# A change to a kernel

A Trainium2 kernel in raw Bass. Each change is traced through the code before it is run; then its result is given, and at the end why.

## The inputs

From the reference program:

~~~python
D_MODEL = 1024
BATCH = 1
SEQ = 256
DEPTH = 2
DEC_BATCH = 1
DEC_SEQ = 512
PAST_LEN = 128
N_MIXERS = 2
D_FF = 2816
FFN_RESIDUAL_WEIGHT = 0.5
CONV_WIDTH = 31
CONV_HALF = CONV_WIDTH // 2
N_HEADS = 8
QK_NOPE_DIM = 128
QK_ROPE_DIM = 64
V_HEAD_DIM = 128
Q_LORA_RANK = 384
KV_LORA_RANK = 256
ROPE_THETA = 10000.0
Q_BLOCK = 128
NORM_EPS = 1e-6
kernel_name = 'hybrid_conformer_mla_encoder'
_drawn_inputs = setup_inputs
def setup_inputs(seed: int = 0) -> dict:
    key = jax.random.key(seed)
    ks = iter(jax.random.split(key, 64))
    def w(shape, fan_in):
        return jax.random.normal(next(ks), shape, jnp.float32) * fan_in ** -0.5
    def g(n):
        return 1.0 + 0.01 * jax.random.normal(next(ks), (n,), jnp.float32)
    def b(n):
        return 0.01 * jax.random.normal(next(ks), (n,), jnp.float32)
    p = {}
    p['x_prompt'] = jax.random.normal(next(ks), (BATCH, SEQ, D_MODEL), jnp.float32)
    p['x_sample'] = jax.random.normal(next(ks), (DEC_BATCH, DEC_SEQ, D_MODEL), jnp.float32)
    def add_ffn(prefix):
        p[prefix + '_pre_g'] = g(D_MODEL)
        p[prefix + '_w_gate'] = w((D_MODEL, D_FF), D_MODEL)
        p[prefix + '_w_up'] = w((D_MODEL, D_FF), D_MODEL)
        p[prefix + '_w_down'] = w((D_FF, D_MODEL), D_FF)
        p[prefix + '_post_g'] = g(D_MODEL)
    add_ffn('l0_ffn1')
    p['l0_mix_pre_g'] = g(D_MODEL)
    p['l0_conv_w_pw1'] = w((D_MODEL, 2 * D_MODEL), D_MODEL)
    p['l0_conv_b_pw1'] = b(2 * D_MODEL)
    p['l0_conv_w_dw'] = w((CONV_WIDTH, D_MODEL), CONV_WIDTH)
    p['l0_conv_b_dw'] = b(D_MODEL)
    p['l0_conv_ln_g'] = g(D_MODEL)
    p['l0_conv_ln_b'] = b(D_MODEL)
    p['l0_conv_w_pw2'] = w((D_MODEL, D_MODEL), D_MODEL)
    p['l0_conv_b_pw2'] = b(D_MODEL)
    p['l0_mix_post_g'] = g(D_MODEL)
    add_ffn('l0_ffn2')
    add_ffn('l1_ffn1')
    p['l1_mix_pre_g'] = g(D_MODEL)
    p['l1_mla_w_dq'] = w((D_MODEL, Q_LORA_RANK), D_MODEL)
    p['l1_mla_q_norm_g'] = g(Q_LORA_RANK)
    p['l1_mla_w_uq'] = w((Q_LORA_RANK, N_HEADS * (QK_NOPE_DIM + QK_ROPE_DIM)), Q_LORA_RANK)
    p['l1_mla_w_dkv'] = w((D_MODEL, KV_LORA_RANK + QK_ROPE_DIM), D_MODEL)
    p['l1_mla_kv_norm_g'] = g(KV_LORA_RANK)
    p['l1_mla_w_uk'] = w((KV_LORA_RANK, N_HEADS * QK_NOPE_DIM), KV_LORA_RANK)
    p['l1_mla_w_uv'] = w((KV_LORA_RANK, N_HEADS * V_HEAD_DIM), KV_LORA_RANK)
    p['l1_mla_w_o'] = w((N_HEADS * V_HEAD_DIM, D_MODEL), N_HEADS * V_HEAD_DIM)
    p['l1_mix_post_g'] = g(D_MODEL)
    add_ffn('l1_ffn2')
    return p
def setup_inputs(seed=0):
    import zlib
    import numpy as np
    out = dict(_drawn_inputs(seed))
    spreads = {}
    factors = {'l0_ffn1_pre_g': 7.749,
     'l0_ffn1_post_g': 8.0,
     'l0_mix_pre_g': 7.321,
     'l0_conv_b_pw1': 4.33,
     'l0_conv_ln_g': 5.233,
     'l0_conv_ln_b': 4.063,
     'l0_mix_post_g': 7.168,
     'l0_ffn2_pre_g': 8.0,
     'l0_ffn2_post_g': 8.0,
     'l1_ffn1_pre_g': 8.0,
     'l1_ffn1_post_g': 8.0,
     'l1_mix_pre_g': 8.0,
     'l1_mla_q_norm_g': 8.0,
     'l1_mla_kv_norm_g': 8.0,
     'l1_mix_post_g': 64.0,
     'l1_ffn2_pre_g': 64.0,
     'l1_ffn2_post_g': 64.0,
     'l0_conv_b_dw': 4.219,
     'l0_conv_b_pw2': 3.575}
    for name, (base, spread) in spreads.items():
        noise = np.random.default_rng([zlib.crc32(name.encode()), seed]).standard_normal(out[name].shape)
        drawn = base * np.exp(spread * noise) if base else spread * noise
        out[name] = __import__('jax').numpy.asarray(drawn.astype(out[name].dtype))
    for name, factor in factors.items():
        out[name] = (out[name] * factor).astype(out[name].dtype)
    return out
~~~

## The kernel

This version passes the check below. Parts that the changes do not touch are left out, as marked.

~~~python
from contextlib import ExitStack
import concourse.bass as bass
from concourse import mybir
F32 = mybir.dt.float32
F32R = mybir.dt.float32r
I32 = mybir.dt.int32
ALU = mybir.AluOpType
ACT = mybir.ActivationFunctionType
AX_X = mybir.AxisListType.X
P = 128
D_MODEL = 1024
KT = D_MODEL // P
D_FF = 2816
PROMPT, SAMPLE = 256, 512
TOK = PROMPT + SAMPLE
HALF = TOK // 2
TT = HALF // P
EPS = 1e-6
CHUNKS = D_FF // P
BLOCKS = ((0, 8), (8, 8), (16, CHUNKS - 16))
RING = 4
UNIT = KT * P
TAPS = 31
PAD = TAPS // 2
SEG = PROMPT + 2 * PAD
PADDED = SEG + SAMPLE + 2 * PAD
CONV_OUT = PADDED - 2 * PAD
HEADS = 8
NOPE, ROPE, VDIM = 128, 64, 128
Q_RANK, KV_RANK = 384, 256
QT, KVT = Q_RANK // P, KV_RANK // P
PAIRS = HEADS // 2
SCALE = float(NOPE + ROPE) ** -0.5
FFN_UNITS = 2 * CHUNKS + KT * len(BLOCKS)
SUBLAYERS = []
# ... lines 36 to 42 left out
UNITS = _unit
VEC = {}
_col = 0
for _name, _n in ([(f"pre{i}", KT) for i in range(6)] + [(f"post{i}", KT) for i in range(6)]
                  + [("b_pw1", 2 * KT), ("b_dw", KT), ("ln_g", KT), ("ln_b", KT), ("b_pw2", KT),
                     ("w_dw", KT * TAPS), ("q_g", QT), ("kv_g", KVT)]):
    VEC[_name] = _col
    _col += _n
VECS = _col
CREDIT = 2
def at(start, count=1):
    return bass.ds(start, count)
def trunk(nc, x_in, weights, vectors, rope_in, ident_in, y_out, stages=len(SUBLAYERS)):
    with ExitStack() as ctx:
        place, spot = [(nc.sbuf_base + 31) // 32 * 32], {}
        def sbuf(name, shape, dt=F32):
            size = 4
            for n in shape[1:]:
                size *= n
            spot[name] = place[0]
            place[0] += (size + 31) // 32 * 32
            return nc.alloc_sbuf_tensor_at(name, shape, dt, offset=spot[name])
        def over(name, shape, offset, dt=F32):
            return nc.alloc_sbuf_tensor_at(name, shape, dt, offset=offset)
        def sem(name):
            return ctx.enter_context(nc.semaphore(name))
        x = sbuf("x", [P, KT, TOK])
        xg = sbuf("xg", [P, 2, KT, TOK], F32R)
# ... lines 71 to 76 left out
        gu = sbuf("gu", [P, 2, 2, HALF])
# ... lines 78 to 82 left out
        r_pre = sbuf("r_pre", [P, 2, HALF])
        mean_w = sbuf("mean_w", [P, P])
        ones_w = sbuf("ones_w", [P, P])
        ident = sbuf("ident", [P, P])
        diag = sbuf("diag", [P, TT, P])
        newton = sbuf("newton", [P, 4, 4 * TT])
        soft = sbuf("soft", [P, 4, 2])
        carrier = sbuf("carrier", [P, 3])
        assert place[0] <= nc.sbuf_usable_end, place[0] - nc.sbuf_usable_end
        cin = over("cin", [P, 2, PADDED], spot["h"])
        cacc = over("cacc", [P, 2, CONV_OUT], spot["h"] + 2 * PADDED * 4)
        KV0, KR = QT, QT + KVT
        v_r = over("v_r", [P, 2, TOK // P, 2 * VDIM], spot["y"], F32R)
        qn_r = over("qn_r", [P, 2, 2, TOK], spot["y"] + TOK // P * 2 * VDIM * 8, F32R)
        kn_r = over("kn_r", [P, 2, 2, TOK], spot["x"], F32R)
        KEYS = SAMPLE // P
        pt_a = [over(f"pt_a{i}", [P, KEYS, 256], spot["x"] + 2 * TOK * 8 + i * KEYS * 1024, F32R) for i in range(2)]
        pt_b = [over(f"pt_b{i}", [P, KEYS, 256], spot["h"] + (i * KT + 6) * TOK * 4, F32R) for i in range(2)]
        pt = [pt_a, pt_b]
        qr_r = over("qr_r", [P, 2, TOK], spot["sq"], F32R)
        rope_tmp = over("rope_tmp", [P, 4, HALF], spot["act_out"])
        table = over("table", [P, 2, TOK], spot["r_post"])
        probs = over("probs", [P, 2, SAMPLE], spot["gu"])
        lat_diag = over("lat_diag", [P, 4, TT, P], spot["act_out"])
        ps = ctx.enter_context(nc.psum_tensor("ps", [P, 8, 512], F32))
        OUT_BANK, SPREAD_BANK, SUM_BANK = 4, 6, 7
        x_kept = nc.dram_tensor("x_kept", (P, KT, TOK), F32, kind="Internal").ap()
        x_loaded, vec_loaded, ident_loaded = sem("x_loaded"), sem("vec_loaded"), sem("ident_loaded")
        w_loaded = [sem(f"w_loaded{s}") for s in range(RING)]
        mean_ready, consts = sem("mean_ready"), sem("consts")
        w_hi, w_split, w_used = sem("w_hi"), sem("w_split"), sem("w_used")
        up_full, scaled, act_done, prod_done = sem("up_full"), sem("scaled"), sem("act_done"), sem("prod_done")
        h_hi, h_done = sem("h_hi"), sem("h_done")
# ... lines 116 to 125 left out
        lat_sq, lat_f = sem("lat_sq"), sem("lat_f")
        proj_full, part_hi, part_done = sem("proj_full"), sem("part_hi"), sem("part_done")
        swapped, rope_part, rotated = sem("swapped"), sem("rope_part"), sem("rotated")
        s_full, s_max, s_nmax, s_exp, s_inv, p_done = (
            sem(n) for n in ("s_full", "s_max", "s_nmax", "s_exp", "s_inv", "p_done"))
        tr_full, pt_hi, pt_done = sem("tr_full"), sem("pt_hi"), sem("pt_done")
        pv_full, o_hi, o_done = sem("pv_full"), sem("o_hi"), sem("o_done")
# ... lines 133 to 135 left out
        def cols(half):
            return slice(half * HALF, (half + 1) * HALF)
        def v(name, k):
            return vec[:, at(VEC[name] + k)]
        def step(b, half, k):
            return (b * 2 + half) * KT + k
        def ffn_items(b):
            return 2 * CHUNKS * sum(kind == "ffn" for kind, *_ in SUBLAYERS[:b])
        def act_items(b):
            return ffn_items(b) + 2 * KT * (b > 1)
        def norm(b, what, half=0):
            base = 4 * b + 2 * (b > 1) + 4 * (b > 4)
            return base + half + {"pre": 0, "inner": 2, "post": 2 + 2 * (b == 1) + 4 * (b == 4)}[what]
        STARTING = ((0, 0), (1, 0), (0, 1), (1, 1))
        STEADY = ((0, 0), (0, 1), (1, 0), (1, 1))
        START_BANKS = (0, 2, OUT_BANK, 2)
        STEADY_BANKS = (0, 2, 0, 2)
        OUTS = tuple((m, half) for m in range(KT) for half in range(2))
        LAST_OUTS = OUTS[:12] + ((6, 0), (7, 0), (6, 1), (7, 1))
        def square_place(half, k):
            if half == 0 and k < 4:
                return gu[:, k // 2, k % 2, :]
            if half == 0 and k < 6:
                return act_out[:, k - 4, :]
            return sq[:, k % 2, :]
        Q_TILES = [(i // 6, (i % 6) * P, (0, PROMPT) if i % 6 < 2 else (PROMPT, SAMPLE)) for i in range(12)]
        LAT_SQ = [gu[:, 0, 0, :], gu[:, 0, 1, :], gu[:, 1, 0, :], gu[:, 1, 1, :], act_out[:, 0, :],
                  act_out[:, 1, :], prod[:, 0, :], prod[:, 1, :], sq[:, 0, :], sq[:, 1, :]]
        LATENTS = QT + KVT
        LAT_PARTS = 2 * (LATENTS + 1)
        PROJ = 13
# ... lines 167 to 175 left out
            def load(u, s):
                sp.wait_ge(w_split, u - (RING - 1))
                sp.dma_start(w_stage[:, at(s), :], weights[at(u), :, :].rearrange("a p n -> p a n")
                             ).then_inc(w_loaded[s], 16)
# ... lines 180 to 195 left out
            def split(u, s, loads):
                pool.wait_ge(w_loaded[s], 16 * loads)
                if not isinstance(u, int) or u >= RING:
                    pool.wait_ge(w_used, u - (RING - 1))
                pool.tensor_tensor(carrier[:, 0:1], carrier[:, 0:1], carrier[:, 0:1], ALU.add)
                pool.tensor_copy(w_ring[:, s, 0, :], w_stage[:, s, :]).then_inc(w_hi, 1)
                pool.wait_ge(w_hi, u + 1)
                pool.tensor_tensor(w_ring[:, s, 1, :], w_stage[:, s, :], w_ring[:, s, 0, :].bitcast(F32),
                                   ALU.subtract).then_inc(w_split, 1)
# ... lines 205 to 213 left out
        def _(pe):
            def mm3(out, w, v, start, stop, release=False):
                mm = pe.matmul(out, w[0], v[0], start=start, stop=False)
                if release:
                    mm.then_inc(w_used, 1)
                pe.matmul(out, w[1], v[0], start=False, stop=False)
                return pe.matmul(out, w[0], v[1], start=False, stop=stop)
            def tile(s, t, n=P):
                return [w_ring[:, s % RING, i, t * P:t * P + n] for i in range(2)]
            def both(t, k, c):
                return [t[:, i, k, c] for i in range(2)]
            def sums(bank, c0, squares, first, last):
                for c in range(TT):
                    mm = pe.matmul(ps[:, bank, c0 + c:c0 + c + 1], squares[:, c * P:(c + 1) * P], ones_w[:, 0:1],
                                   start=first and c == 0, stop=last, skip_group_check=True)
                return mm
            def spread(no, bank=SPREAD_BANK, d=None):
                pe.wait_ge(diag_ready, no + 1)
                pe.matmul(ps[:, bank, 0:HALF], ones_w[:, :], (diag[:, :, :] if d is None else d
                          ).rearrange("p a n -> p (a n)"), start=True, stop=True).then_inc(spread_full, 1)
            def pre_square(b, half, k):
                pe.wait_ge(pre_sq, step(b, half, k) + 1)
                if half == 1 and k == 0:
                    pe.wait_ge(sums_read, norm(b, "pre") + 1)
                mm = sums(SUM_BANK, 0, square_place(half, k), k == 0, k == KT - 1)
                mm.then_inc(pre_sq_used, 1)
            def post_square(b, half):
                pe.wait_ge(acc_done, 2 * b + half + 1)
                sums(SPREAD_BANK, 0, acc[:, half, :], True, True).then_inc(sums_full, 1)
            def up_item(q, bank, s, half, release, starting=None, n=None):
                for k in range(KT):
# ... lines 245 to 263 left out
                    if starting is not None and n == 2 and k >= 2:
                        pre_square(starting, 1, k - 2)
                mm.then_inc(up_full, 1)
                if starting is not None and n == 2:
                    pre_square(starting, 1, KT - 2)
                    pre_square(starting, 1, KT - 1)
            def up_start(b, unit, q):
                for n, (j, half) in enumerate(STARTING):
                    pe.wait_ge(w_split, unit + 2 * j + 2)
                    if n == 2:
                        pe.wait_ge(y_done, SUBLAYERS[b][3] + CREDIT)
                    elif q + n >= 2:
                        pe.wait_ge(scaled, q + n - 1)
                    up_item(q + n, START_BANKS[n], unit + 2 * j, half, n == 3 or (n == 0 and b > 0),
                            starting=b, n=n)
            def up_pair(q, unit, s):
                for n, (j, half) in enumerate(STEADY):
                    if half == 0:
                        pe.wait_ge(w_split, unit + (2 * j + 2))
                    pe.wait_ge(scaled, q + (n - 1))
                    up_item(q, STEADY_BANKS[n], s + 2 * j, half, half == 0)
            def out_items(d, unit, s, src, nk, outs, release_first=True, need=None, last_of=None):
                m0 = outs[0][0]
                for n, (m, half) in enumerate(outs):
# ... lines 288 to 292 left out
                    for k in range(nk):
# ... lines 294 to 297 left out
                        if last_of is not None and (n, k) == (15, nk // 2):
                            spread(norm(last_of, "post", 0))
                    mm.then_inc(out_full, 1)
            def attention(b, unit):
                up_q = SUBLAYERS[b][2] + 4
# ... lines 303 to 307 left out
                for g in range(4):
                    tiles = range(QT) if g < 2 else range(QT, LATENTS)
                    for t in tiles:
                        mm = sums(SUM_BANK, g * TT, LAT_SQ[2 * t + g % 2], t == tiles[0], t == tiles[-1])
                        if g == 0 and t == 0:
                            mm.then_inc(w_used, 1)
                    mm.then_inc(sums_full, 1)
                for g in range(4):
                    spread(norm(b, "inner") + g, g, lat_diag[:, g, :, :])
                with pe.Fori(0, PAIRS) as p:
                    base = unit + 2 * QT
                    s = base % RING
                    for n in range(PROJ):
                        if n == 0:
                            pe.wait_ge(part_done, p * PROJ + LAT_PARTS)
                            pe.wait_ge(o_done, p * 6)
                        elif n > 3:
                            pe.wait_ge(part_done, p * PROJ + (LAT_PARTS + n - 3))
                        bank = n % 4
                        if n in (0, 4, 6, 10):
                            pe.wait_ge(w_split, p * 4 + (base + (0, 4, 6, 10).index(n) + 1))
# ... lines 329 to 342 left out
                        else:
                            for i in range(2):
                                t = (n - 10) * 2 + i
                                for k in range(KVT):
                                    mm = mm3(ps[:, bank, i * 256:(i + 1) * 256],
                                             both(h, KV0 + k, slice(t * P, (t + 1) * P)),
                                             tile(s + 3, 2 * k, 256), k == 0, k == KVT - 1,
                                             release=rel and k == 0 and i == 0)
                        mm.then_inc(proj_full, 1)
                    def scores(i):
                        head, q0, (k0, nk) = Q_TILES[i]
                        if i == 0:
                            pe.wait_ge(part_done, p * PROJ + (LAT_PARTS + PROJ))
                        pe.wait_ge(s_exp, p * 12 + max(i - 1, 0))
                        out = ps[:, 4 + i % 2, 0:nk]
                        qs, ks = slice(q0, q0 + P), slice(k0, k0 + nk)
                        mm3(out, both(qn_r, head, qs), both(kn_r, head, ks), True, False, release=(i == 0))
                        r = slice(head * ROPE, (head + 1) * ROPE)
                        mm3(out, [qr_r[r, j, qs] for j in range(2)], [h[r, j, KR, ks] for j in range(2)],
                            False, True).then_inc(s_full, 1)
                    def transposes(i):
                        head, q0, (k0, nk) = Q_TILES[i]
                        pe.wait_ge(p_done, p * 12 + (i + 1))
                        if i % 2 == 0:
                            pe.wait_ge(pt_done, p * 6 + i // 2)
                        for t in range(nk // P):
                            c = (t % 2) * 256 + (i % 2) * P
                            mm = pe.transpose(ps[:, 6 + t // 2, c:c + P], probs[:, i % 2, t * P:(t + 1) * P],
                                              ident[:, :])
                        mm.then_inc(tr_full, 1)
                    def values(j):
                        head, q0, (k0, nk) = Q_TILES[2 * j]
                        pe.wait_ge(pt_done, p * 6 + (j + 1))
                        if j >= 4:
                            pe.wait_ge(o_done, p * 6 + (j - 3))
                        for t in range(nk // P):
                            mm = mm3(ps[:, j % 4, 0:256],
                                     [v_r[:, i, k0 // P + t, head * VDIM:(head + 1) * VDIM] for i in range(2)],
                                     [pt[j % 2][i][:, t, :] for i in range(2)], t == 0, t == nk // P - 1)
                        mm.then_inc(pv_full, 1)
                    for i in range(14):
                        if i < 12:
                            scores(i)
                        if i >= 3 and i % 2 == 1:
                            values((i - 3) // 2)
                        if 1 <= i < 13:
                            transposes(i - 1)
            pe.wait_ge(mean_ready, 3)
            pe.wait_ge(ident_loaded, 16)
            for b, (kind, unit, q, d) in enumerate(todo):
                up_start(b, unit, q)
                if kind == "ffn":
                    for n, (c0, nc_) in enumerate(BLOCKS):
# ... lines 396 to 406 left out
                elif kind == "conv":
                    with pe.Fori(1, KT // 2) as i:
                        up_pair(i * 4 + q, i * 4 + unit, unit)
                    for k in range(KT):
                        pe.wait_ge(conv_done, k + 1)
                        for half in range(2):
                            mm = pe.matmul(ps[:, SPREAD_BANK + half, 0:HALF], mean_w[:, :], y[:, k, cols(half)],
                                           start=(k == 0), stop=(k == KT - 1))
                    mm.then_inc(mean_full, 1)
                    for half in range(2):
                        for k in range(KT):
# ... lines 418 to 424 left out
                else:
                    attention(b, unit)
                    pe.wait_ge(o_done, 6 * PAIRS)
                    ub = unit + 2 * QT + 4 * PAIRS
                    out_items(d, ub, ub, xg, KT, LAST_OUTS, release_first=False, last_of=b)
# ... lines 430 to 432 left out
        def _(act):
            def input_hi(b, half, k):
                if b == 0:
                    act.wait_ge(x_loaded, 16)
                else:
                    act.wait_ge(x_done, step(b - 1, half, k) + 1)
                act.activation(xg[:, 0, k, cols(half)], x[:, k, cols(half)], ACT.Copy,
                               scale=v(f"pre{b}", k)).then_inc(xg_hi, 1)
            def input_square(b, half, k):
                if half == 1:
                    act.wait_ge(pre_sq_used, step(b, half, k) - 1)
                act.activation(square_place(half, k), x[:, k, cols(half)], ACT.Square).then_inc(pre_sq, 1)
            def output_square(d, n, m, half):
                act.wait_ge(y_done, d + (n + 1 + CREDIT))
                act.activation(sq[:, n % 2, :], y[:, m, cols(half)], ACT.Square).then_inc(sq_done, 1)
            def ffn_item(q, g, par, c, half):
                act.wait_ge(scaled, q + 1)
                act.activation(act_out[:, par, :], gu[:, par, 0, :], ACT.Silu).then_inc(act_done, 1)
                act.wait_ge(prod_done, g + 1)
                act.activation(h[:, 0, at(c), cols(half)], prod[:, par:par + 1, :], ACT.Copy).then_inc(h_hi, 1)
            def conv_item(q, par, c):
                act.wait_ge(scaled, q + 1)
                act.activation(carrier[:, 1 + par:2 + par], gu[:, par, 1, 0:1], ACT.Copy)
                act.activation(act_out[:, par, :], gu[:, par, 1, :], ACT.Sigmoid,
                               bias=v("b_pw1", c + KT)).then_inc(act_done, 1)
            def start(b, d):
                for k in range(KT - 2):
# ... lines 460 to 475 left out
            def swap(src, half):
                for g in range(4):
                    to = g ^ 1
                    ins = act.activation(rope_tmp[32 * to:32 * to + 32, 0, :], src[32 * g:32 * g + 32],
                                         ACT.Copy)
                ins.then_inc(swapped, 1)
            def attention(b, q):
# ... lines 483 to 492 left out
                for n in range(2 * LATENTS):
                    act.wait_ge(lat_f, n + 1)
                    act.activation(h[:, 0, n // 2, cols(n % 2)], prod[:, n % 2, :], ACT.Copy).then_inc(part_hi, 1)
                act.wait_ge(part_done, 2 * LATENTS)
                for half in range(2):
                    if half == 1:
                        act.wait_ge(part_done, 2 * LATENTS + 1)
                    swap(y[:, KR, cols(half)], half)
                    act.wait_ge(rotated, half + 1)
                    act.activation(h[:, 0, KR, cols(half)], rope_tmp[:, 3, :], ACT.Copy).then_inc(part_hi, 1)
                act.wait_ge(x_saved, 16)
                act.wait_ge(part_done, LAT_PARTS)
                with act.Fori(0, PAIRS) as p:
                    for n in range(PROJ):
                        act.wait_ge(proj_full, p * PROJ + (n + 1))
                        bank, half = n % 4, n % 2
                        if n < 4:
                            act.activation(qn_r[:, 0, n // 2, cols(half)], ps[:, bank, 0:HALF], ACT.Copy
                                           ).then_inc(part_hi, 1)
                        elif n < 6:
                            act.wait_ge(part_done, p * PROJ + (LAT_PARTS + n))
                            swap(ps[:, bank, 0:HALF], half)
                            act.wait_ge(rotated, p * 2 + (n - 4 + 3))
# ... lines 516 to 521 left out
                            act.activation(v_r[:, 0, t:t + 2, :],
                                           ps[:, bank, :].rearrange("p (a n) -> p a n", a=2), ACT.Copy
                                           ).then_inc(part_hi, 1)
                    def expo(i):
                        nk = Q_TILES[i][2][1]
                        act.wait_ge(s_nmax, p * 12 + (i + 1))
                        act.wait_ge(tr_full, p * 12 + max(i - 1, 0))
                        act.activation(probs[:, i % 2, 0:nk], ps[:, 4 + i % 2, 0:nk], ACT.Exp,
                                       bias=soft[:, 1, i % 2:i % 2 + 1], scale=SCALE,
                                       accum_out=soft[:, 2, i % 2:i % 2 + 1]).then_inc(s_exp, 1)
                    def turned(j):
                        nk = Q_TILES[2 * j][2][1]
                        act.wait_ge(tr_full, p * 12 + (2 * j + 2))
                        act.wait_ge(pv_full, p * 6 + max(j - 1, 0))
                        for g in range(nk // 256):
                            ins = act.activation(pt[j % 2][0][:, 2 * g:2 * g + 2, :],
                                                 ps[:, 6 + g, :].rearrange("p (a n) -> p a n", a=2), ACT.Copy)
                        ins.then_inc(pt_hi, 1)
                    def output(j):
                        head, q0, _ = Q_TILES[2 * j]
                        act.wait_ge(pv_full, p * 6 + (j + 1))
                        act.activation(xg[:, 0, at(p * 2 + head), q0:q0 + 256], ps[:, j % 4:j % 4 + 1, 0:256],
                                       ACT.Copy).then_inc(o_hi, 1)
                    for i in range(16):
                        if i < 12:
                            expo(i)
                        if i >= 2 and i % 2 == 0 and i < 14:
                            turned((i - 2) // 2)
                        if i >= 5 and i % 2 == 1:
                            output((i - 5) // 2)
                act.wait_ge(o_done, 6 * PAIRS)
                act.dma_start(x[:, :, :], x_kept).then_inc(x_back, 16)
            act.wait_ge(vec_loaded, 16)
            start(0, 0)
            for b, (kind, unit, q, d) in enumerate(todo):
                g = ffn_items(b)
# ... lines 558 to 567 left out
                elif kind == "conv":
# ... lines 569 to 579 left out
                    for n in range(2 * KT):
# ... lines 581 to 584 left out
                        act.activation(act_out[:, k % 2, :], prod[:, k % 2, :], ACT.Silu,
                                       bias=v("ln_b", k)).then_inc(ln_act, 1)
                        act.wait_ge(ln_act, n + 1)
                        act.activation(xg[:, 0, k, cols(half)], act_out[:, k % 2, :], ACT.Copy).then_inc(ln_hi, 1)
                else:
                    attention(b, q)
# ... lines 591 to 598 left out
        def _(dve):
            steps = [0]
            def stepped(ins):
                steps[0] += 1
                ins.then_inc(newton_step, 1)
                dve.wait_ge(newton_step, steps[0])
            def read_sums(src, c0, n, count):
                dve.tensor_scalar(newton[:, 0, c0:c0 + n], src, 1.0 / count, EPS, ALU.mult, ALU.add
                                  ).then_inc(sums_read, 1)
            def inverse_root(n):
                v_, r, a, b_ = (newton[:, i, 0:n] for i in range(4))
                stepped(dve.tensor_scalar(a.bitcast(I32), v_.bitcast(I32), 1, None, ALU.logical_shift_right))
                stepped(dve.tensor_scalar(r.bitcast(I32), a.bitcast(I32), -1.0, float(0x5F3759DF),
                                          ALU.mult, ALU.add))
                for _ in range(3):
                    stepped(dve.scalar_tensor_tensor(a, r, -0.5, r, ALU.mult, ALU.mult))
                    stepped(dve.tensor_tensor(b_, a, v_, ALU.mult))
                    stepped(dve.scalar_tensor_tensor(r, b_, 1.5, r, ALU.add, ALU.mult))
            def diagonals(to, c0):
                for c in range(TT):
                    ins = dve.tensor_scalar(to[:, c, :], ident[:, :], newton[:, 1, c0 + c:c0 + c + 1], None, ALU.mult)
                ins.then_inc(diag_ready, 1)
            copied = [0]
            def take_spread(no, out):
                dve.wait_ge(spread_full, no + 1)
                dve.tensor_copy(out, ps[:, SPREAD_BANK, 0:HALF]).then_inc(rms_done, 1)
                copied[0] += 1
                dve.wait_ge(rms_done, copied[0])
            def pre_read(b, half):
                dve.wait_ge(pre_sq_used, step(b, half, KT - 1) + 1)
                read_sums(ps[:, SUM_BANK, 0:TT], 0, TT, D_MODEL)
                dve.wait_ge(sums_read, norm(b, "pre", half) + 1)
            def pre_rms(b, half):
                inverse_root(TT)
                diagonals(diag, 0)
                take_spread(norm(b, "pre", half), r_pre[:, half, :])
            def post_rms(b, half):
                no = norm(b, "post", half)
                dve.wait_ge(sums_full, 2 * b + 4 * (b > 3) + half + 1)
                read_sums(ps[:, SPREAD_BANK, 0:TT], 0, TT, D_MODEL)
                dve.wait_ge(sums_read, no + 1)
                inverse_root(TT)
                diagonals(diag, 0)
                take_spread(no, r_post[:, half, :])
            def input_lo(b, half, k):
                dve.wait_ge(xg_hi, step(b, half, k) + 1)
                dve.scalar_tensor_tensor(xg[:, 1, k, cols(half)], x[:, k, cols(half)], v(f"pre{b}", k),
                                         xg[:, 0, k, cols(half)].bitcast(F32), ALU.mult, ALU.subtract
                                         ).then_inc(xg_done, 1)
# ... lines 648 to 669 left out
            def scale_item(kind, q, bank, par, j, half):
                dve.wait_ge(up_full, q + 1)
                dst = y[:, 2 * j:2 * j + 2, cols(half)] if kind == "mla" else gu[:, par, :, :]
                dve.tensor_tensor(dst, ps[:, bank:bank + 2, 0:HALF],
                                  r_pre[:, half:half + 1, :].broadcast_to([P, 2, HALF]), ALU.mult
                                  ).then_inc(scaled, 1)
            def ffn_item(a, g, par, c, half):
                dve.wait_ge(act_done, a + 1)
                dve.tensor_tensor(prod[:, par, :], act_out[:, par, :], gu[:, par, 1, :], ALU.mult
                                  ).then_inc(prod_done, 1)
                dve.wait_ge(h_hi, g + 1)
                dve.tensor_tensor(h[:, 1, at(c), cols(half)], prod[:, par:par + 1, :],
                                  h[:, 0, at(c), cols(half)].bitcast(F32), ALU.subtract).then_inc(h_done, 1)
            def take_out(d, n, m, half, first, bias=None):
                dve.wait_ge(out_full, d + (n + 1))
                dst = y[:, at(m), cols(half)]
                src = ps[:, OUT_BANK + n % 2:OUT_BANK + n % 2 + 1, 0:HALF]
                if bias is not None:
                    dve.tensor_scalar(dst, src, bias, None, ALU.add).then_inc(y_done, 1)
                elif first:
                    dve.tensor_copy(dst, src).then_inc(y_done, 1)
                else:
                    dve.tensor_tensor(dst, dst, src, ALU.add).then_inc(y_done, 1)
            def sum_square(b, n, m, half):
                dve.wait_ge(sq_done, 2 * KT * b + n + 1)
                if m == 0:
                    ins = dve.tensor_copy(acc[:, half, :], sq[:, n % 2, :])
                else:
                    ins = dve.tensor_tensor(acc[:, half, :], acc[:, half, :], sq[:, n % 2, :], ALU.add)
                if m == KT - 1:
                    ins.then_inc(acc_done, 1)
# ... lines 701 to 720 left out
            def glu(a, par, c, half, slot):
                dve.wait_ge(act_done, a + 1)
                spans = (((0, PROMPT, PAD), (PROMPT, HALF, SEG + PAD)) if half == 0
                         else ((0, HALF, SEG + PAD + HALF - PROMPT),))
                for f, t, to in spans:
                    dve.scalar_tensor_tensor(cin[:, slot, to:to + t - f], gu[:, par, 0, f:t], v("b_pw1", c),
                                             act_out[:, par, f:t], ALU.add, ALU.mult).then_inc(conv_in, 1)
# ... lines 728 to 746 left out
            def layer_norm():
# ... lines 748 to 752 left out
                def ln_lo(n):
                    half, k = n // KT, n % KT
                    dve.wait_ge(ln_hi, n + 1)
                    dve.tensor_tensor(xg[:, 1, k, cols(half)], act_out[:, k % 2, :],
                                      xg[:, 0, k, cols(half)].bitcast(F32), ALU.subtract).then_inc(ln_split, 1)
                for n in range(2 * KT):
# ... lines 759 to 769 left out
                    dve.scalar_tensor_tensor(prod[:, k % 2, :], y[:, k, cols(half)], v("ln_g", k),
                                             ps[:, SPREAD_BANK + half, 0:HALF], ALU.mult, ALU.mult).then_inc(ln_done, 1)
                    if n >= 1:
                        ln_lo(n - 1)
                ln_lo(2 * KT - 1)
            def rotate(src, half, n, put_lo):
                dve.wait_ge(swapped, n + 1)
                dve.tensor_tensor(rope_tmp[:, 1, :], src, table[:, 0, cols(half)], ALU.mult).then_inc(rope_part, 1)
                dve.tensor_tensor(rope_tmp[:, 2, :], rope_tmp[:, 0, :], table[:, 1, cols(half)], ALU.mult
                                  ).then_inc(rope_part, 1)
                dve.wait_ge(rope_part, n * 2 + 2)
                dve.tensor_tensor(rope_tmp[:, 3, :], rope_tmp[:, 1, :], rope_tmp[:, 2, :], ALU.add
                                  ).then_inc(rotated, 1)
            def attention(b, q):
# ... lines 784 to 788 left out
                for g in range(2):
                    dve.tensor_copy(newton[:, 3, g:g + 1], ident[:, 0:1]).then_inc(sums_read, 1)
                dve.wait_ge(sums_read, norm(b, "inner") + 4)
                inverse_root(4 * TT)
                for g in range(4):
                    diagonals(lat_diag[:, g, :, :], g * TT)
                dve.wait_ge(spread_full, norm(b, "inner") + 4)
                def lat_lo(n):
                    dve.wait_ge(part_hi, n + 1)
                    dve.tensor_tensor(h[:, 1, n // 2, cols(n % 2)], prod[:, n % 2, :],
                                      h[:, 0, n // 2, cols(n % 2)].bitcast(F32), ALU.subtract
                                      ).then_inc(part_done, 1)
                for n in range(2 * LATENTS):
                    t, half = n // 2, n % 2
                    gamma = v("q_g", t) if t < QT else v("kv_g", t - QT)
                    if n >= 2:
                        dve.wait_ge(part_done, n - 1)
                    dve.scalar_tensor_tensor(prod[:, half, :], y[:, t, cols(half)], gamma,
                                             ps[:, 2 * (t >= QT) + half, 0:HALF], ALU.mult, ALU.mult
                                             ).then_inc(lat_f, 1)
                    if n >= 1:
                        lat_lo(n - 1)
                lat_lo(2 * LATENTS - 1)
                dve.wait_ge(table_loaded, 16)
                for half in range(2):
                    rotate(y[:, KR, cols(half)], half, half, None)
                    dve.wait_ge(part_hi, 2 * LATENTS + half + 1)
                    dve.tensor_tensor(h[:, 1, KR, cols(half)], rope_tmp[:, 3, :],
                                      h[:, 0, KR, cols(half)].bitcast(F32), ALU.subtract).then_inc(part_done, 1)
                dve.wait_ge(x_saved, 16)
                with dve.Fori(0, PAIRS) as p:
                    for n in range(PROJ):
                        bank, half = n % 4, n % 2
                        if n in (4, 5):
                            dve.wait_ge(proj_full, p * PROJ + (n + 1))
                            rotate(ps[:, bank, 0:HALF], half, p * 2 + (n - 2), None)
                        dve.wait_ge(part_hi, p * PROJ + (LAT_PARTS + n + 1))
                        src = ps[:, bank, 0:HALF]
                        if n < 4:
# ... lines 828 to 833 left out
                        else:
                            t = (n - 10) * 2
                            hi, lo = (v_r[:, i, t:t + 2, :] for i in range(2))
                            src = ps[:, bank, :].rearrange("p (a n) -> p a n", a=2)
                        dve.tensor_tensor(lo, src, hi.bitcast(F32), ALU.subtract).then_inc(part_done, 1)
                    def row_max(i):
                        nk, s = Q_TILES[i][2][1], i % 2
                        dve.wait_ge(s_full, p * 12 + (i + 1))
                        dve.tensor_reduce(soft[:, 0, s:s + 1], ps[:, 4 + s, 0:nk], AX_X, ALU.max).then_inc(s_max, 1)
                        dve.wait_ge(s_max, p * 12 + (i + 1))
                        dve.tensor_scalar(soft[:, 1, s:s + 1], soft[:, 0, s:s + 1], -SCALE, None, ALU.mult
                                          ).then_inc(s_nmax, 1)
                    def divide(i):
                        nk, s = Q_TILES[i][2][1], i % 2
                        dve.wait_ge(s_exp, p * 12 + (i + 1))
                        dve.reciprocal(soft[:, 3, s:s + 1], soft[:, 2, s:s + 1]).then_inc(s_inv, 1)
                        dve.wait_ge(s_inv, p * 12 + (i + 1))
                        dve.tensor_scalar(probs[:, s, 0:nk], probs[:, s, 0:nk], soft[:, 3, s:s + 1], None,
                                          ALU.mult).then_inc(p_done, 1)
                    def turned(j):
                        nk = Q_TILES[2 * j][2][1]
                        dve.wait_ge(pt_hi, p * 6 + (j + 1))
                        for g in range(nk // 256):
                            ins = dve.tensor_tensor(pt[j % 2][1][:, 2 * g:2 * g + 2, :],
                                                    ps[:, 6 + g, :].rearrange("p (a n) -> p a n", a=2),
                                                    pt[j % 2][0][:, 2 * g:2 * g + 2, :].bitcast(F32),
                                                    ALU.subtract)
                        ins.then_inc(pt_done, 1)
                    def output(j):
                        head, q0, _ = Q_TILES[2 * j]
                        dve.wait_ge(o_hi, p * 6 + (j + 1))
                        dve.tensor_tensor(xg[:, 1, at(p * 2 + head), q0:q0 + 256], ps[:, j % 4:j % 4 + 1, 0:256],
                                          xg[:, 0, at(p * 2 + head), q0:q0 + 256].bitcast(F32), ALU.subtract
                                          ).then_inc(o_done, 1)
                    for i in range(17):
                        if i < 12:
                            row_max(i)
                        if 1 <= i < 13:
                            divide(i - 1)
                        if i >= 3 and i % 2 == 1 and i < 15:
                            turned((i - 3) // 2)
                        if i >= 6 and i % 2 == 0:
                            output((i - 6) // 2)
            dve.wait_ge(vec_loaded, 16)
            dve.tensor_scalar(half_post[:, :], vec[:, VEC["post0"]:VEC["post0"] + 6 * KT], 0.5, None,
                              ALU.mult).then_inc(consts, 1)
            dve.wait_ge(ident_loaded, 16)
            for i in range(CREDIT):
                dve.memset(acc[:, i, :], 0.0).then_inc(y_done, 1)
# ... lines 883 to 945 left out
WEIGHT_SETS = (("ffn", "l0_ffn1_"), ("conv", "l0_conv_"), ("ffn", "l0_ffn2_"),
               ("ffn", "l1_ffn1_"), ("mla", "l1_mla_"), ("ffn", "l1_ffn2_"))
PRE = ("l0_ffn1_pre_g", "l0_mix_pre_g", "l0_ffn2_pre_g", "l1_ffn1_pre_g", "l1_mix_pre_g", "l1_ffn2_pre_g")
POST = tuple(n.replace("_pre_", "_post_") for n in PRE)
def kernel(**inputs):
# ... lines 951 to 954 left out
    def tiles(w, m):
        return w[:, m * P:(m + 1) * P].reshape(-1, P, P).transpose(1, 0, 2)
    units = np.zeros((UNITS, P, KT, P), np.float32)
    u = 0
    def put(t):
        nonlocal u
        units[u, :, :t.shape[1]] = t
        u += 1
# ... lines 963 to 997 left out
    def column(name, t):
        t = t.reshape(-1, P).T
        vectors[:, VEC[name]:VEC[name] + t.shape[1]] = t
# ... lines 1001 to 1018 left out
    args = [nc.dram_tensor(n, t.shape, F32, kind="ExternalInput").ap() for n, t in arrays.items()]
    out = nc.dram_tensor("y_out", (P, KT, TOK), F32, kind="ExternalOutput").ap()
# ... lines 1021 to 1025 left out
~~~

## The check

Each version is built for the chip and then run in the instruction-level simulator with its race detector on. The run must end, and the outputs must be finite and agree with the reference within bounds. A version can fail by a data race, a semaphore race, a deadlock, NaN or inf, wrong values, a read of memory that it has not written, or a refusal by the build. The simulator fills memory that was never written with NaN and refuses most reads of bytes that still belong to an earlier tile. The race detector takes semaphore waits and drains, with what follows from them, as order. Queue order serves between TensorE's matmuls and transposes, except in the row-tile case below; on another engine it does not order a compute instruction's write after an earlier compute instruction's read, whatever the distance. It also counts as data races, when nothing orders them, two engines on one PSUM bank and 32-partition quadrant, reads included; two matmuls from different row tiles of one tiling mode into one bank and quadrant; and two Pool instructions in which different Q7 cores both read or both write the same 16 partitions, the cores being counted from each operand's start partition. A wait on an engine's compute instruction covers its earlier compute instructions. Most reads of SBUF or PSUM bytes last written under another tensor's name are refused, padding included.

## Change 1, to the kernel above

~~~diff
--- before.py
+++ after.py
@@ -50,6 +50,7 @@
     _col += _n
 VECS = _col
 CREDIT = 2
+SCORE_BUFS = 3
 def at(start, count=1):
     return bass.ds(start, count)
 def trunk(nc, x_in, weights, vectors, rope_in, ident_in, y_out, stages=len(SUBLAYERS)):
@@ -86,7 +87,7 @@
         ident = sbuf("ident", [P, P])
         diag = sbuf("diag", [P, TT, P])
         newton = sbuf("newton", [P, 4, 4 * TT])
-        soft = sbuf("soft", [P, 4, 2])
+        soft = sbuf("soft", [P, 4, SCORE_BUFS])
         carrier = sbuf("carrier", [P, 3])
         assert place[0] <= nc.sbuf_usable_end, place[0] - nc.sbuf_usable_end
         cin = over("cin", [P, 2, PADDED], spot["h"])
@@ -102,10 +103,11 @@
         qr_r = over("qr_r", [P, 2, TOK], spot["sq"], F32R)
         rope_tmp = over("rope_tmp", [P, 4, HALF], spot["act_out"])
         table = over("table", [P, 2, TOK], spot["r_post"])
-        probs = over("probs", [P, 2, SAMPLE], spot["gu"])
+        probs = over("probs", [P, SCORE_BUFS, SAMPLE], spot["gu"])
         lat_diag = over("lat_diag", [P, 4, TT, P], spot["act_out"])
         ps = ctx.enter_context(nc.psum_tensor("ps", [P, 8, 512], F32))
         OUT_BANK, SPREAD_BANK, SUM_BANK = 4, 6, 7
+        SCORE_BANKS = (4, 5, 3)
         x_kept = nc.dram_tensor("x_kept", (P, KT, TOK), F32, kind="Internal").ap()
         x_loaded, vec_loaded, ident_loaded = sem("x_loaded"), sem("vec_loaded"), sem("ident_loaded")
         w_loaded = [sem(f"w_loaded{s}") for s in range(RING)]
@@ -319,7 +321,7 @@
                     s = base % RING
                     for n in range(PROJ):
                         if n == 0:
-                            pe.wait_ge(part_done, p * PROJ + LAT_PARTS)
+                            pe.wait_ge(part_done, 2 * QT)
                             pe.wait_ge(o_done, p * 6)
                         elif n > 3:
                             pe.wait_ge(part_done, p * PROJ + (LAT_PARTS + n - 3))
@@ -353,8 +355,8 @@
                         head, q0, (k0, nk) = Q_TILES[i]
                         if i == 0:
                             pe.wait_ge(part_done, p * PROJ + (LAT_PARTS + PROJ))
-                        pe.wait_ge(s_exp, p * 12 + max(i - 1, 0))
-                        out = ps[:, 4 + i % 2, 0:nk]
+                        pe.wait_ge(s_exp, p * 12 + max(i - 2, 0))
+                        out = ps[:, SCORE_BANKS[i % SCORE_BUFS], 0:nk]
                         qs, ks = slice(q0, q0 + P), slice(k0, k0 + nk)
                         mm3(out, both(qn_r, head, qs), both(kn_r, head, ks), True, False, release=(i == 0))
                         r = slice(head * ROPE, (head + 1) * ROPE)
@@ -367,26 +369,26 @@
                             pe.wait_ge(pt_done, p * 6 + i // 2)
                         for t in range(nk // P):
                             c = (t % 2) * 256 + (i % 2) * P
-                            mm = pe.transpose(ps[:, 6 + t // 2, c:c + P], probs[:, i % 2, t * P:(t + 1) * P],
+                            mm = pe.transpose(ps[:, 6 + t // 2, c:c + P], probs[:, i % SCORE_BUFS, t * P:(t + 1) * P],
                                               ident[:, :])
                         mm.then_inc(tr_full, 1)
                     def values(j):
                         head, q0, (k0, nk) = Q_TILES[2 * j]
                         pe.wait_ge(pt_done, p * 6 + (j + 1))
-                        if j >= 4:
-                            pe.wait_ge(o_done, p * 6 + (j - 3))
+                        if j >= 2:
+                            pe.wait_ge(o_done, p * 6 + (j - 1))
                         for t in range(nk // P):
-                            mm = mm3(ps[:, j % 4, 0:256],
+                            mm = mm3(ps[:, j % 2, 0:256],
                                      [v_r[:, i, k0 // P + t, head * VDIM:(head + 1) * VDIM] for i in range(2)],
                                      [pt[j % 2][i][:, t, :] for i in range(2)], t == 0, t == nk // P - 1)
                         mm.then_inc(pv_full, 1)
-                    for i in range(14):
+                    for i in range(16):
                         if i < 12:
                             scores(i)
-                        if i >= 3 and i % 2 == 1:
-                            values((i - 3) // 2)
-                        if 1 <= i < 13:
-                            transposes(i - 1)
+                        if 2 <= i < 14:
+                            transposes(i - 2)
+                        if i >= 5 and i % 2 == 1:
+                            values((i - 5) // 2)
             pe.wait_ge(mean_ready, 3)
             pe.wait_ge(ident_loaded, 16)
             for b, (kind, unit, q, d) in enumerate(todo):
@@ -501,7 +503,6 @@
                     act.wait_ge(rotated, half + 1)
                     act.activation(h[:, 0, KR, cols(half)], rope_tmp[:, 3, :], ACT.Copy).then_inc(part_hi, 1)
                 act.wait_ge(x_saved, 16)
-                act.wait_ge(part_done, LAT_PARTS)
                 with act.Fori(0, PAIRS) as p:
                     for n in range(PROJ):
                         act.wait_ge(proj_full, p * PROJ + (n + 1))
@@ -525,10 +526,11 @@
                     def expo(i):
                         nk = Q_TILES[i][2][1]
                         act.wait_ge(s_nmax, p * 12 + (i + 1))
-                        act.wait_ge(tr_full, p * 12 + max(i - 1, 0))
-                        act.activation(probs[:, i % 2, 0:nk], ps[:, 4 + i % 2, 0:nk], ACT.Exp,
-                                       bias=soft[:, 1, i % 2:i % 2 + 1], scale=SCALE,
-                                       accum_out=soft[:, 2, i % 2:i % 2 + 1]).then_inc(s_exp, 1)
+                        act.wait_ge(tr_full, p * 12 + max(i - 2, 0))
+                        s = i % SCORE_BUFS
+                        act.activation(probs[:, s, 0:nk], ps[:, SCORE_BANKS[s], 0:nk], ACT.Exp,
+                                       bias=soft[:, 1, s:s + 1], scale=SCALE,
+                                       accum_out=soft[:, 2, s:s + 1]).then_inc(s_exp, 1)
                     def turned(j):
                         nk = Q_TILES[2 * j][2][1]
                         act.wait_ge(tr_full, p * 12 + (2 * j + 2))
@@ -540,15 +542,15 @@
                     def output(j):
                         head, q0, _ = Q_TILES[2 * j]
                         act.wait_ge(pv_full, p * 6 + (j + 1))
-                        act.activation(xg[:, 0, at(p * 2 + head), q0:q0 + 256], ps[:, j % 4:j % 4 + 1, 0:256],
+                        act.activation(xg[:, 0, at(p * 2 + head), q0:q0 + 256], ps[:, j % 2:j % 2 + 1, 0:256],
                                        ACT.Copy).then_inc(o_hi, 1)
-                    for i in range(16):
+                    for i in range(17):
                         if i < 12:
                             expo(i)
-                        if i >= 2 and i % 2 == 0 and i < 14:
-                            turned((i - 2) // 2)
-                        if i >= 5 and i % 2 == 1:
-                            output((i - 5) // 2)
+                        if i >= 3 and i % 2 == 1 and i < 15:
+                            turned((i - 3) // 2)
+                        if i >= 6 and i % 2 == 0:
+                            output((i - 6) // 2)
                 act.wait_ge(o_done, 6 * PAIRS)
                 act.dma_start(x[:, :, :], x_kept).then_inc(x_back, 16)
             act.wait_ge(vec_loaded, 16)
@@ -837,14 +839,14 @@
                             src = ps[:, bank, :].rearrange("p (a n) -> p a n", a=2)
                         dve.tensor_tensor(lo, src, hi.bitcast(F32), ALU.subtract).then_inc(part_done, 1)
                     def row_max(i):
-                        nk, s = Q_TILES[i][2][1], i % 2
+                        nk, s = Q_TILES[i][2][1], i % SCORE_BUFS
                         dve.wait_ge(s_full, p * 12 + (i + 1))
-                        dve.tensor_reduce(soft[:, 0, s:s + 1], ps[:, 4 + s, 0:nk], AX_X, ALU.max).then_inc(s_max, 1)
+                        dve.tensor_reduce(soft[:, 0, s:s + 1], ps[:, SCORE_BANKS[s], 0:nk], AX_X, ALU.max).then_inc(s_max, 1)
                         dve.wait_ge(s_max, p * 12 + (i + 1))
                         dve.tensor_scalar(soft[:, 1, s:s + 1], soft[:, 0, s:s + 1], -SCALE, None, ALU.mult
                                           ).then_inc(s_nmax, 1)
                     def divide(i):
-                        nk, s = Q_TILES[i][2][1], i % 2
+                        nk, s = Q_TILES[i][2][1], i % SCORE_BUFS
                         dve.wait_ge(s_exp, p * 12 + (i + 1))
                         dve.reciprocal(soft[:, 3, s:s + 1], soft[:, 2, s:s + 1]).then_inc(s_inv, 1)
                         dve.wait_ge(s_inv, p * 12 + (i + 1))
@@ -862,18 +864,18 @@
                     def output(j):
                         head, q0, _ = Q_TILES[2 * j]
                         dve.wait_ge(o_hi, p * 6 + (j + 1))
-                        dve.tensor_tensor(xg[:, 1, at(p * 2 + head), q0:q0 + 256], ps[:, j % 4:j % 4 + 1, 0:256],
+                        dve.tensor_tensor(xg[:, 1, at(p * 2 + head), q0:q0 + 256], ps[:, j % 2:j % 2 + 1, 0:256],
                                           xg[:, 0, at(p * 2 + head), q0:q0 + 256].bitcast(F32), ALU.subtract
                                           ).then_inc(o_done, 1)
-                    for i in range(17):
+                    for i in range(18):
                         if i < 12:
                             row_max(i)
                         if 1 <= i < 13:
                             divide(i - 1)
-                        if i >= 3 and i % 2 == 1 and i < 15:
-                            turned((i - 3) // 2)
-                        if i >= 6 and i % 2 == 0:
-                            output((i - 6) // 2)
+                        if i >= 4 and i % 2 == 0 and i < 16:
+                            turned((i - 4) // 2)
+                        if i >= 7 and i % 2 == 1:
+                            output((i - 7) // 2)
             dve.wait_ge(vec_loaded, 16)
             dve.tensor_scalar(half_post[:, :], vec[:, VEC["post0"]:VEC["post0"] + 6 * KT], 0.5, None,
                               ALU.mult).then_inc(consts, 1)
~~~

### Trace

1. The hunks, in order.
 - `SCORE_BUFS = 3` is a new constant.
 - `soft` goes from `[P, 4, 2]` to `[P, 4, 3]`.
 - `probs` over `gu` goes from 2 to 3 slots of 512 floats.
 - `SCORE_BANKS = (4, 5, 3)` is new.
 - In the PE projections, n == 0 waits for `part_done >= 2 * QT` in place of `p * PROJ + LAT_PARTS`.
 - `scores` waits for `s_exp` i-2 and takes three banks.
 - `transposes` reads slot i%3.
 - `values` uses banks j%2 and waits for `o_done` j-1. The PE loop runs 16 trips with transposes two behind and values five behind.
 - ACT loses `act.wait_ge(part_done, LAT_PARTS)` before its pair loop.
 - `expo` uses three slots and waits for `tr_full` i-2. ACT's `output` uses banks j%2, and its loop has 17 trips.
 - On DVE, `row_max` and `divide` use three slots, `output` uses banks j%2, and the loop has 18 trips.

2. Space. `gu` is 2·2·384·4 = 6144 bytes per partition; `probs` is now 3·512·4 = 6144, so it fits exactly. `soft` goes from 32 to 48 bytes, padded to 64, a growth of 32 bytes. The total cannot be formed from the printed lines. Every slot of `probs` is written by `expo` over 0:nk before `divide` and the transposes read 0:nk, under the same name.

3. Score bank reuse. `scores(3)` writes bank 4 after `s_exp >= p*12+1`, so `expo(0)` has read it. `expo(0)` had waited for `s_nmax`, which follows `row_max(0)`. `scores(11)` writes bank 3 after `s_exp >= 9`, which covers `expo(8)`. Is bank 3 still a projection bank when `scores(2)` writes it? `scores(0)` waits for `part_done >= p*13 + 25`, all 13 projections of the pair read. That closes it inside the pair. Towards the next pair, `pe.wait_ge(o_done, p * 6)` follows all outputs, which follow `expo(11)`.

4. `soft` and `probs` reuse. `expo(3)` writes slot 0 of `probs` and `soft[:, 2, 0]` after `tr_full >= 1`. The transposes of tile 0 waited for `p_done >= 1`, so `divide(0)` has also finished. `row_max(3)` writes `soft[:, 0, 0]` after `s_full` 4, which lies behind `s_exp` 1 and therefore behind `s_nmax` 1. `divide(3)` writes `soft[:, 3, 0]` behind `s_exp` 4, behind `tr_full` 1, behind `p_done` 1. For a new pair, `tr_full >= p*12` and `o_done >= p*6` cover the old readers.

5. Values. Bank j%2 is rewritten at j=2 after `o_done >= p*6+1`, meaning DVE's `output(0)` is complete; that had waited for `o_hi` 1, ACT's read. At j=5 the wait is p*6+4, which covers `output(3)`. `pt[j % 2]` is still protected by `pv_full` j-1 in ACT's `turned`. DVE's write of the low half waits for `pt_hi`, which comes after that.

6. Does the new skew deadlock? `values(j)` is at PE trip 2j+5, and `transposes(2j+2)` at trip 2j+4 needs `pt_done` j+1. DVE `turned(j)` is at its trip 2j+4, after `row_max(2j+4)`; PE issues `scores(2j+4)` before that transpose. ACT `turned(j)` is at trip 2j+3 after `expo(2j+3)`, which needs `tr_full` 2j+1, issued at PE trip 2j+2. `values(j)` needs `output(j-2)`, at ACT trip 2j+2 and DVE trip 2j+3; these need scores only up to 2j+3. At the end, PE trip 15 runs `values(5)`, ACT trip 16 `output(5)`, DVE trip 17 `output(5)`. Every j from 0 to 5 occurs once on each engine, and by the order of trips above there is no cycle.

7. ACT's removed wait. What may it write earlier? Its first writes are `qn_r[:, 0, 0]` at n=0, 1 and `qn_r[:, 0, 1]` at n=2, 3. `qn_r` starts 6·2·128·8 = 12288 bytes into `y`; with 3072 bytes per tile those are `y` tiles 4 and 5. Tile 5 is KR. DVE's latent reads of tile 4 are finished by `act.wait_ge(part_done, 2 * LATENTS)`. Its reads of KR in `rotate` are finished by `act.wait_ge(rotated, half + 1)` at half 1. ACT's own reads of KR in `swap` are ordered through `swapped` and `rotated`. The only thing the removed wait added was DVE's last subtract, which reads `rope_tmp[:, 3]` and `h`. ACT next writes `rope_tmp` at n=4, after `part_done >= LAT_PARTS + 4`. The removal closes.

8. The weakened PE wait at p=0. QT=3, KVT=2, LATENTS=5, so 2*QT = 6 and LAT_PARTS = 12. For operands, the q latents `h` tiles 0 to 2 are complete with `part_done` 6, from `lat_lo(5)`. The matmul lines for n<10 are left out in part. The key projections sit behind n>3, which still waits for `LAT_PARTS + n - 3`.

9. What about the output banks? `bank = n % 4`, so n=0 to 3 write banks 0 to 3. Just before, `spread(norm(b, "inner") + g, g, lat_diag[:, g, :, :])` filled banks 0 to 3. DVE reads them in the latent loop as `ps[:, 2 * (t >= QT) + half, 0:HALF]`: trips 0 to 5 read banks 0 and 1; trips 6, 7, 8, 9 read banks 2, 3, 2, 3.

10. Which of those reads does `part_done >= 6` cover? DVE's queue runs the scaled product of trip 6, then `lat_lo(5)`, which makes the sixth increment. So trips 0 to 6 are covered. Trips 7 (bank 3), 8 (bank 2) and 9 (bank 3) come afterwards. Projections n=0 and 1 are safe in banks 0 and 1.

11. Projection n=2 writes bank 2 and n=3 writes bank 3. The printed waits are `if n == 0` and `elif n > 3`; n=2 and 3 have none, and `w_split` is waited for only at 0, 4, 6 and 10. Does `w_split` carry the order? It comes from Pool, which waits for `w_loaded` and `w_used`; these count loads and PE's own releases, nothing from DVE's latent trips. `o_done >= 0` is empty at p=0. `proj_full` runs from PE towards ACT and gives PE no order.

12. So PE's matmul of n=2 into bank 2 and DVE's trip 8 read of bank 2 are unordered, in all four quadrants; n=3 against trips 7 and 9 on bank 3 likewise. The Trainium skill's PSUM page says that a TensorE write and a VectorE access on one bank and quadrant collide without arbitration and return wrong data, and that a semaphore guard by bank is needed. The old wait for 12 covered all ten trips. In later pairs PE has already passed `part_done >= 25` in `scores(0)`, so only p=0 is exposed.

13. Some lines between the `w_split` wait and the v branch are left out; the diff does not change them, and the verdict rests on the printed waits. The three-deep score pipeline closes throughout. The forecast is a data race at the first pair's projections 2 and 3, where kv spread factors may be overwritten while DVE still needs them. Wrong values could follow from the same overlap, but the missing order itself is met first and holds on every schedule.

Verdict before the run: it fails with a data race (chance of passing: 6 in 100).

### Result

The version failed with a data race.

~~~text
PsumBankConflict: PSUM bank conflict (core 0): DVE READ(ps) and the earlier PE WRITE(ps) both use PSUM bank 2, partitions 0-31, and nothing orders them: the earlier instruction is PE instruction #11346 and engine DVE is only synchronized with PE instructions through #11326.
Prior Instruction I-7017 :  PE Matmult out=[dt.float32@ps_set+1024:[[4096, 128], [1, 384]]] in=[dt.float32r@h_51_set:[[12288, 128], [1, 384]], dt.float32r@w_ring_53_set+5504:[[8192, 128], [1, 128]]] start_tensor_calc=False stop_tensor_calc=False tile_size=(128, 128) tile_position=(0, 0) 
Current Instruction I-15336 : DVE TensorScalarPtr wait:S[part_done]>=7 out=[dt.float32@prod_59_set:[[768, 128], [1, 384]]] in=[dt.float32@y_52_set+3072:[[6144, 128], [1, 384]], dt.float32@vec_55_set+396:[[397, 128], [1, 1]], dt.float32@ps_set+1024:[[4096, 128], [1, 384]]] op0=AluOpType.mult reverse0=False op1=AluOpType.mult reverse1=False apply_transpose=False is_tensor_scalar_addr=False is_scalar_tensor_tensor=True is_tensor_tensor_scan=False negate_second_output=False  update:S[lat_f]++1
~~~

## Trying a fix

Steps 9 to 12 found it: Matmult I-7017 writes `ps` at +1024, bank 2, for projection n=2, against trip 8's read, I-15336, with `part_done>=7`. Projections 2 and 3 need counts 9 and 10, while the first two keep the early start.

~~~diff
--- before.py
+++ after.py
@@ -324,4 +324,6 @@
                             pe.wait_ge(part_done, 2 * QT)
                             pe.wait_ge(o_done, p * 6)
+                        elif n in (2, 3):
+                            pe.wait_ge(part_done, 2 * LATENTS - 3 + n)
                         elif n > 3:
                             pe.wait_ge(part_done, p * PROJ + (LAT_PARTS + n - 3))
~~~

Count 9 comes from `lat_lo(8)`, behind trip 8's read of bank 2; count 10 comes from `lat_lo(9)`, behind trip 9's read of bank 3. DVE reaches both with only ACT's copies, so no cycle forms, and later pairs have passed these counts. The remaining risk is a second fault, hidden so far, in the three-slot score pipeline or at ACT's removed wait; the trace closes both, apart from left-out lines. Chance of passing: 88 in 100.

The patched version passed the check.

The run confirms that the order on banks 2 and 3 was the fault and that the three-slot pipeline passes with it; the patched version was not run on a chip. The patch cures the fault with one count more than needed. "need counts 9 and 10" is false: `lat_lo(n - 1)` follows trip n's product, so 8 and 9 suffice.

## Why change 1 failed

The rule comes from the checker and the Trainium skill's PSUM page: two engines on one bank and quadrant need an order, for reads and writes alike. Before the change, the wait for `LAT_PARTS` = 12 at the first projection supplied it for all four banks at once.

A chip could give wrong values: the PSUM page gives no arbitration, and a matmul that runs before the late trips have read overwrites factors still needed (not run).

The trace in hindsight. Steps 9 to 12 decided it: the order of banks over the latent trips, and the count of trips that six increments cover. The message names the bank 2 pair of step 12. The bank 3 pairs, trips 7 and 9 against n=3, follow from the code but are not in the message. Steps 8, 11 and 13 rested partly on left-out projection lines; the result settles that no left-out line orders n=2. The patched version keeps the three score banks, the 16, 17 and 18 trip loops and the removed ACT wait, so steps 3 to 7 agree with its simulator pass.

To carry over. When a wait is lowered so that a consumer starts earlier, check not only that its operands are ready but also which PSUM banks its first outputs reuse, and whether the lower count, or another wait, still orders every pending access of another engine to each bank.
